# A change to a kernel

A Trainium2 kernel in raw Bass. Each change is traced through the code before it is run; then its result is given, and at the end why.

## The inputs

From the reference program:

~~~python
D_MODEL = 1024
BATCH = 1
SEQ = 256
DEPTH = 4
N_MIXERS = 3
N_MLA_LAYERS = (DEPTH + 2) // 3
N_SWA_LAYERS = (DEPTH + 1) // 3
N_FOX_LAYERS = DEPTH // 3
BLOCK = 128
NEG_INF = -1e30
RMS_EPS = 1e-6
LN_EPS = 1e-5
DEEPNORM_ALPHA = (2 * DEPTH) ** 0.25
DEEPNORM_BETA = (8 * DEPTH) ** -0.25
MLA_HEADS = 16
MLA_NOPE_DIM = 64
MLA_ROPE_DIM = 32
MLA_V_DIM = 64
MLA_Q_RANK = 384
MLA_KV_RANK = 256
ROPE_THETA = 10000.0
MLA_WIDTH = MLA_HEADS * MLA_V_DIM
MLA_IN = MLA_Q_RANK + MLA_KV_RANK + MLA_ROPE_DIM + MLA_WIDTH
SWA_Q_HEADS = 16
SWA_KV_HEADS = 4
SWA_GROUP = SWA_Q_HEADS // SWA_KV_HEADS
SWA_HEAD_DIM = 64
WINDOW = 128
SWA_WIDTH = SWA_Q_HEADS * SWA_HEAD_DIM
SWA_KV_WIDTH = SWA_KV_HEADS * SWA_HEAD_DIM
SWA_IN = 2 * SWA_WIDTH + 2 * SWA_KV_WIDTH
FOX_HEADS = 16
FOX_HEAD_DIM = 64
FOX_WIDTH = FOX_HEADS * FOX_HEAD_DIM
FOX_IN = 4 * FOX_WIDTH + FOX_HEADS
DEPTH_2 = 1
POOL_WINDOWS = (2, 4, 8, 16)
POOL_GROUPS = len(POOL_WINDOWS)
POOL_WIDTH = D_MODEL // 2
EPS = 1e-6
def setup_inputs(seed=0):
    out = dict(first_inputs(seed))
    for name, value in second_inputs(seed + 1).items():
        if name != "x":
            out[name + "_2"] = value
    return out
def setup_inputs(seed=0):
    import zlib
    import numpy as np
    out = dict(_drawn_inputs(seed))
    spreads = {}
    factors = {'mla_q_norm': 8.0,
     'mla_kv_norm': 8.0,
     'swa_sinks': 8.0,
     'b_ada_2': 4.449,
     'norm_mix_g_2': 8.0,
     'pool_scale_2': 3.227,
     'norm_ffn_g_2': 23.878,
     'norm_final_g_2': 7.813}
    for name, (base, spread) in spreads.items():
        noise = np.random.default_rng([zlib.crc32(name.encode()), seed]).standard_normal(out[name].shape)
        drawn = base * np.exp(spread * noise) if base else spread * noise
        out[name] = jnp.asarray(drawn.astype(out[name].dtype))
    for name, factor in factors.items():
        out[name] = (out[name] * factor).astype(out[name].dtype)
    return out
~~~

## The kernel

This version passes the check below. Parts that the changes do not touch are left out, as marked.

~~~python
import concourse.bass as bass
import numpy as np
from concourse import mybir
from contextlib import ExitStack
F32 = mybir.dt.float32
F32R = mybir.dt.float32r
U32 = mybir.dt.uint32
ALU = mybir.AluOpType
ACT = mybir.ActivationFunctionType
AX = mybir.AxisListType
P = 128
S = 256
B = S // P
D = 1024
KD = D // P
DEPTH = 4
ALPHA = float((2 * DEPTH) ** 0.25)
LN_EPS = 1e-5
RMS_EPS = 1e-6
NEG = -1e30
HEADS = 16
HD = 64
Q_RANK, KV_RANK, ROPE = 384, 256, 32
MLA_DK = HD + ROPE
MLA_IN = Q_RANK + KV_RANK + ROPE + D
LATENT = Q_RANK + KV_RANK
MLA_GATE = LATENT + ROPE
SWA_KV = 4
SWA_GROUP = HEADS // SWA_KV
WINDOW = 128
MOBA_HEADS = 8
AW = MOBA_HEADS * HD
ROT = HD // 4
POOL_WINDOWS = (2, 4, 8, 16)
PG = len(POOL_WINDOWS)
PEER_HEADS = 8
GT = 4
NKEYS = 128
TOPK = 16
HK = PEER_HEADS * TOPK
COLS = 512
CK = 4
CHUNK = CK * COLS
PIECE = CHUNK // 2
PACE = 15
PK = CK // 2
RAW = 2
RING = 4
PAIRS = 2
ADA_UNITS = 6 * D // COLS // DEPTH
ARENA = NKEYS * S
X_TOK = 22528
REST = X_TOK + B * D
KEPT = [("ident", P), ("iota", NKEYS), ("zeros", P)]
TABLES = KEPT + [("causal", 384), ("dist", 384), ("ones", S),
                 ("mcos", 32), ("msin", 32), ("bcos", 16), ("bsin", 16), ("headrow", HEADS)]
KEPT_W = sum(n for _, n in KEPT)
TABLE_W = sum(n for _, n in TABLES)
def rope_table(theta, dim, fn):
    inv = (np.float32(theta) ** (-np.arange(0, dim, 2, dtype=np.float32) / np.float32(dim))).astype(np.float32)
    ang = np.arange(S, dtype=np.float32)[:, None] * inv[None, :]
    return fn(ang).astype(np.float32).reshape(B, P, dim // 2).transpose(1, 0, 2).reshape(P, -1)
# ... lines 63 to 81 left out
def forget_rows():
    rows = np.zeros((P, 2, S), np.float32)
    for r in (0, HD):
        rows[r:r + HEADS, 0] = 1.0
        rows[r + 32:r + 32 + HEADS, 1] = 1.0
    return rows.reshape(P, 2 * S)
def pool_bands():
    out = np.zeros((PG, S, S), np.float32)
    for g, w in enumerate(POOL_WINDOWS):
        for t in range(S):
            lo = max(t + 1 - w, 0)
            out[g, lo:t + 1, t] = np.float32(1.0) / np.float32(min(t + 1, w))
            out[g, t, t] -= 1.0
    return np.ascontiguousarray(out.reshape(PG, B, P, S).transpose(2, 1, 0, 3)).reshape(P, B * PG * S)
class Unit:
    def __init__(self, plan, kind, dst, how, ktiles=KD, cols=COLS, pieces=0, k0=0, col0=0, tiles=4, width=P, pair=None):
        self.kind, self.dst, self.how = kind, dst, how
        self.ktiles, self.cols, self.pieces, self.k0, self.col0 = ktiles, cols, pieces, k0, col0
        self.tiles, self.width = tiles, width
        self.n = len(plan)
        self.pair = self.n % PAIRS if pair is None else pair
# ... lines 103 to 113 left out
COPY2 = [("act", "copy"), ("dve", "copy")]
# ... lines 115 to 117 left out
def build(nc, x_in, stream, table_in, bands_in, ln_in, mla_norm_in, sinks_in, wf_in, bf_in, c_in, bada_in, g2_in,
          pool_w_in, pool_scale_in, aug_in, keys_in, x_spill, mod_rows, out):
    n_chunks = stream.shape[0]
    with ExitStack() as ctx:
        def sb(name, shape, dt=F32):
            return ctx.enter_context(nc.sbuf_tensor(name, shape, dt))
        def sem(name):
            return ctx.enter_context(nc.semaphore(name))
# ... lines 126 to 135 left out
        scratch = sb("scratch", [P, 6 * 384])
# ... lines 137 to 150 left out
        banks = ctx.enter_context(nc.psum_tensor("banks", [P, 8, COLS], F32))
        def const(name):
            names = [n for n, _ in TABLES]
            a = sum(n for _, n in TABLES[:names.index(name)])
            n = dict(TABLES)[name]
            if a < KEPT_W:
                return kept[:, a:a + n]
            return arena[:, REST + a - KEPT_W:REST + a - KEPT_W + n]
        def cut(at, *dims):
            n = int(np.prod(dims))
            v = arena[:, at:at + n]
            if len(dims) == 1:
                return v
            names = "abc"[:len(dims)]
            spec = {names[k]: dims[k] for k in range(1, len(dims))}
            return v.rearrange(f"p ({' '.join(names)}) -> p {' '.join(names)}", **spec)
        def bank_of(unit, part):
            return banks[:, 2 * unit.pair + part, :]
        ident = const("ident")
        x_tok = cut(X_TOK, B, D)
        ln_gb = cut(28928, 2, D)
# ... lines 172 to 180 left out
        moba = dict(mod=cut(0, 6, D), h=cut(6144, B, D), u=cut(8192, B, AW), q=cut(9216, B, AW), k=cut(10240, B, AW),
                    v=cut(11264, B, AW), gates=cut(12288, B, 2 * D), qT=cut(16384, 4, S), kT=cut(17408, 4, S),
                    o=cut(18432, B, AW), diffT=cut(20480, PG, S), m=cut(6144, B, D), pw=cut(26112, PG, P),
                    tmp=cut(27136, 4, MOBA_HEADS, 8), ps=cut(27392, PG),
                    bands=cut(29184, B, PG, S))
        peer = dict(h=cut(6144, B, D), qT=cut(8192, 2 * PEER_HEADS, S), keys=cut(12288, 2 * PEER_HEADS * NKEYS),
                    scores=cut(28672, B, 2 * PEER_HEADS, NKEYS), pick=cut(22528, B, 3, HK),
                    cand=cut(24576, PEER_HEADS, TOPK * TOPK), eq=cut(26624, PEER_HEADS, TOPK * TOPK))
        top = [scratch[:, 512 * n:512 * (n + 1)] for n in range(3)]
        sv, sif = (top[n].rearrange("p (b j k) -> p b j k", b=B, k=TOPK) for n in (0, 2))
        si = top[1].bitcast(U32).rearrange("p (b j k) -> p b j k", b=B, k=TOPK)
        cv = cut(23296, B, PEER_HEADS, TOPK)
        ci = arena[:, 23552:23808].bitcast(U32).rearrange("p (b h k) -> p b h k", b=B, h=PEER_HEADS)
        cpart = arena[:, 23808:24064].bitcast(U32).rearrange("p (a n) -> p a n", a=2)
        cpf = cut(24064, 2, HK)
        hidx = scratch[:, 1536:2304].rearrange("p (a t) -> p a t", a=3)
        hot1 = scratch[:, 0:512].rearrange("p (k t n) -> p k t n", k=2, t=GT)
        hot2 = scratch[:, 512:1536].rearrange("p (k t n) -> p k t n", k=2, t=GT)
        backT, x_end, gate2, final_gain, y_end = cut(0, KD, S), cut(2048, B, D), cut(4096, D), cut(5120, D), cut(6144, B, D)
        hidden = arena[:, :].rearrange("p (n t) -> p n t", t=S)
        plan = []
        def turn_units(dstT, tiles, width=P, how=COPY2, t_at=0):
            found = []
            for t0 in range(0, tiles, 4):
                n = min(4, tiles - t0)
                cuts = [(t_at + t0, t_at + t0 + min(n, 2))] + ([(t_at + t0 + 2, t_at + t0 + n)] if n > 2 else [])
                dst = [cut if dstT is None else dstT[0:width, cut[0]:cut[1]] for cut in cuts]
                found.append(Unit(plan, "turn", dst, how[:len(dst)], col0=t0, tiles=n, width=width))
            return found
        def split_turn_units(tiles, t_at=0):
            return turn_units(None, tiles, how=SPLIT2, t_at=t_at)
        def token_units(dst, width, how=COPY2, pieces=4, **k):
            return [Unit(plan, "token", [dst[:, b, c:min(c + COLS, width)] for b in range(B)], how,
                         cols=min(COLS, width - c), pieces=pieces, **k) for c in range(0, width, COLS)]
        def feature_units(dst, tiles, how=COPY2):
            return [Unit(plan, "feature", [dst[:, t:t + 2], dst[:, t + 2:t + 4]], how, pieces=4) for t in range(0, tiles, 4)]
        def residual_units():
            return [Unit(plan, "token", [x_tok[:, b, c:c + COLS] for b in range(B)],
                         [("dve", "residual")] * 2, pieces=4) for c in range(0, D, COLS)]
        def ada_units(l):
            return [Unit(plan, "own", [mod_row[0:1, n % 2]], [("dve", "add")], pieces=KD // PK)
                    for n in range(ADA_UNITS * l, ADA_UNITS * (l + 1))]
        layers = []
        for l in range(DEPTH):
            kind = ("mla", "swa", "fox")[l % 3]
            L = dict(kind=kind, l=l)
            L["xT"] = split_turn_units(KD)
            if kind == "mla":
# ... lines 229 to 235 left out
                L["oT"] = split_turn_units(KD)
            elif kind == "swa":
                L["q"] = feature_units(attn["qT"], KD, [("act", "scaled"), ("dve", "scaled")])
                L["kv"] = [Unit(plan, "mixed", [attn["kT"][:, 0:2], attn["v"][:, :, 0:256]], COPY2, pieces=4)]
                L["gate"] = token_units(attn["gate"], D, SILU2)
                L["ada"] = ada_units(l)
                L["oT"] = split_turn_units(KD)
            else:
                L["q"] = feature_units(attn["qT"], KD)
                L["f"] = [Unit(plan, "own", [forget[:, 0]], [("dve", "add_bias")])]
                L["k"] = feature_units(attn["kT"], KD)
                L["v"] = token_units(attn["v"], D)
# ... lines 248 to 252 left out
        M = dict(kind="moba", l=DEPTH)
# ... lines 254 to 258 left out
        M["gates"] = token_units(moba["gates"], 2 * D, SIGM2)
        M["diffT"] = [Unit(plan, "own", [moba["diffT"][:, 0:2], moba["diffT"][:, 2:4]], COPY2)]
        M["mixT"] = [Unit(plan, "own", [(0, 2), (2, 4)], [("both", "pool_scale")] * 2)]
        M["qT"] = turn_units(moba["qT"], 4)
        M["kT"] = turn_units(moba["kT"], 4)
        M["oT"] = split_turn_units(4, t_at=4)
        M["pool"] = [Unit(plan, "token", [moba["m"][:, b, c * COLS:(c + 1) * COLS] for b in range(B)], [("dve", "gate_pool")] * 2,
                          ktiles=4, pieces=2, col0=c) for c in range(2)]
        M["attn"] = [Unit(plan, "token", [moba["m"][:, b, c * COLS:(c + 1) * COLS] for b in range(B)], [("dve", "gate_attn")] * 2,
                          ktiles=4, pieces=2, k0=4, col0=c) for c in range(2)]
        M["mT"] = split_turn_units(KD)
        M["out"] = [Unit(plan, "token", [x_tok[:, b, c:c + COLS] for b in range(B)], [("dve", "gate1")] * 2, col0=c, pieces=4)
                    for c in range(0, D, COLS)]
        E = {}
        E["hT"] = split_turn_units(KD)
        E["q"] = feature_units(peer["qT"], 2 * PEER_HEADS)
        E["scores"] = [Unit(plan, "own", [peer["scores"][:, b, 4 * j:4 * j + 4] for b in range(B)], COPY2) for j in range(4)]
        E["pick"] = [Unit(plan, "turn", [hidx[:, 0:2], hidx[:, 2:3]], COPY2, tiles=3, pair=3)]
        kept_loaded = sem("kept_loaded")
        x_loaded, tables_loaded, ln_loaded, norm_loaded = sem("x_loaded"), sem("tables_loaded"), sem("ln_loaded"), sem("norm_loaded")
        spilled, keys_loaded, end_loaded = sem("spilled"), sem("keys_loaded"), sem("end_loaded")
        piece_hi, piece_lo, hidden_hi, hidden_lo = sem("piece_hi"), sem("piece_lo"), sem("hidden_hi"), sem("hidden_lo")
        fox_loaded, moba_loaded, g2_loaded, aug_loaded = sem("fox_loaded"), sem("moba_loaded"), sem("g2_loaded"), sem("aug_loaded")
        chunk_landed = [sem(f"chunk_landed{s}") for s in range(RAW)]
        piece_used, unit_full = sem("piece_used"), sem("unit_full")
        evac_act, evac_dve = sem("evac_act"), sem("evac_dve")
        x_ready, x_half, h_half = sem("x_ready"), sem("x_half"), sem("h_half")
        ln_used = sem("ln_used")
        dve_order, act_order = sem("dve_order"), sem("act_order")
        var_ready, dev_ready = sem("var_ready"), sem("dev_ready")
        squares_ready, latent_ready, gate_silu = sem("squares_ready"), sem("latent_ready"), sem("gate_silu")
        q_roped, k_roped, k_built = sem("q_roped"), sem("k_roped"), sem("k_built")
        scores_full, scores_taken, max_ready = sem("scores_full"), sem("scores_taken"), sem("max_ready")
        probs_ready, probsT_full, probsT_ready = sem("probs_ready"), sem("probsT_full"), sem("probsT_ready")
        out_full, out_taken = sem("out_full"), sem("out_taken")
        f_abs, f_exp, aug_ready = sem("f_abs"), sem("f_exp"), sem("aug_ready")
        c_loaded, mod_stored, mod_loaded = sem("c_loaded"), sem("mod_stored"), sem("mod_loaded")
        bada_loaded = [sem(f"bada_loaded{s}") for s in range(2)]
        c_silu, c_rep, h_ready, merged_ready = sem("c_silu"), sem("c_rep"), sem("h_ready"), sem("merged_ready")
        eps_ready = sem("eps_ready")
        shifted_ready, exp_ready, pick_ready = sem("shifted_ready"), sem("exp_ready"), sem("pick_ready")
        a_taken = sem("a_taken")
        wf_split = sem("wf_split")
        key_matched = sem("key_matched")
        hot_ready, g_full, g_taken = sem("hot_ready"), sem("g_full"), sem("g_taken")
        back_copied, back_full, rms_ready, stored = sem("back_copied"), sem("back_full"), sem("rms_ready"), sem("stored")
        evac_sem = {"act": evac_act, "dve": evac_dve}
        def wait_full(eng, unit):
            if unit.pieces:
                eng.wait_ge(piece_used, unit.pieces_done)
            else:
                eng.wait_ge(unit_full, unit.fulls)
        def wait_put(eng, units):
            for e in ("act", "dve"):
                counts = [part[e] for u in units for part in u.part_count if e in part]
                if counts:
                    eng.wait_ge(evac_sem[e], max(counts))
        block = ctx.enter_context(nc.Block())
        n_pieces = 2 * n_chunks
        FIRST_U = n_pieces - 2 * NKEYS
        FIRST_V = n_pieces - NKEYS
        HALF = NKEYS // 2
        @block.sync
        def _(sp):
# ... lines 323 to 326 left out
            sp.dma_start(arena[:, REST:REST + TABLE_W - KEPT_W], table_in[:, KEPT_W:]).then_inc(tables_loaded, 16)
            with sp.Fori(1, n_chunks // RAW) as turn:
                for s in range(RAW):
                    sp.wait_ge(piece_lo, 2 * RAW * turn - 2 * RAW + 2 * s + 2)
                    sp.dma_start(raw[:, s], stream[RAW * turn + s]).then_inc(chunk_landed[s], 16)
            for b in range(B):
                sp.wait_ge(rms_ready, b + 1)
# ... lines 334 to 336 left out
        def _(pool):
            def load(dst, src, signal):
                pool.dma_start(dst, src).then_inc(signal, 16)
            def rows(src):
                return src.partition_broadcast(P)
            load(c_col[:, :], c_in, c_loaded)
            load(mla["g"], rows(mla_norm_in[0]), norm_loaded)
            load(ln_gb.rearrange("p a n -> p (a n)"), rows(ln_in[0]), ln_loaded)
            load(sink[:, :], rows(sinks_in), fox_loaded)
            load(wf[:, :, :], wf_in, fox_loaded)
            load(bf[:, :], bf_in, fox_loaded)
            def load_bias(n):
                load(mod_row[0:1, n % 2], bada_in[:, n * COLS:(n + 1) * COLS], bada_loaded[n % 2])
# ... lines 350 to 385 left out
        def _(pe):
            piece = [0]
            def bank_free(unit):
                if unit.n >= PAIRS and unit.pair < PAIRS:
                    wait_put(pe, [plan[unit.n - PAIRS]])
            def take_piece():
                pe.wait_ge(piece_lo, piece[0] + 1)
                s = piece[0] % RING
                return [w[:, s].rearrange("p (k n) -> p k n", n=COLS) for w in (w_hi, w_lo)]
            def drop_piece(mm):
                piece[0] += 1
                mm.then_inc(piece_used, 1)
            def parts_product(out, stationary, moving, first, last, **k):
                pe.matmul(out, stationary[0], moving[0], start=first, stop=False, **k)
                pe.matmul(out, stationary[0], moving[1], start=False, stop=False, **k)
                return pe.matmul(out, stationary[1], moving[0], start=False, stop=last, **k)
            def project(unit, late=()):
# ... lines 403 to 405 left out
                for _ in range(unit.pieces):
# ... lines 407 to 430 left out
                    drop_piece(mm)
            def turn(unit, src):
                bank_free(unit)
                for t in range(unit.tiles):
                    for b in range(B):
                        c = (unit.col0 + t) * unit.width
                        mm = pe.transpose(bank_of(unit, t // 2)[0:unit.width, (t % 2) * S + b * P:(t % 2) * S + (b + 1) * P],
                                          src[:, b, c:c + unit.width], ident)
                mm.then_inc(unit_full, 1)
            heads_done = [0]
            def ada_piece(units, i):
                u, first = units[i // (KD // PK)], i % (KD // PK) * PK
                if first == 0:
                    pe.wait_ge(c_rep, 1)
                    bank_free(u)
                w = take_piece()
                for k in range(first, first + PK):
                    mm = parts_product(bank_of(u, 0), [c[:, k:k + 1].broadcast_to([P, P]) for c in (c_hi, c_lo)],
                                       [x[:, k % PK] for x in w], k == 0, k == KD - 1)
                drop_piece(mm)
            def attention(heads, q, k, v, fox=False, ada=()):
                g0 = heads_done[0]
                def scores(h):
# ... lines 454 to 468 left out
                def turn_probs(h):
                    g = g0 + h
                    pe.wait_ge(probs_ready, g + 1)
                    if g >= 1:
                        pe.wait_ge(probsT_ready, g)
                    for c in range(3):
                        mm = pe.transpose(banks[:, 6, c * P:(c + 1) * P], probs[:, g % 2, c * P:(c + 1) * P], ident)
                    mm.then_inc(probsT_full, 1)
                def outputs(h):
                    g = g0 + h
                    pe.wait_ge(probsT_ready, g + 1)
                    if g >= 1:
                        pe.wait_ge(out_taken, g)
                    o = banks[:, 7, 0:2 * HD]
                    pt = probsT[:, g % 2]
                    pe.matmul(o[:, 0:HD], pt[:, 0:P], v(h, 0), start=True, stop=True, skip_group_check=True)
                    pe.matmul(o[:, HD:2 * HD], pt[:, P:2 * P], v(h, 0), start=False, stop=False, skip_group_check=True)
                    pe.matmul(o[:, HD:2 * HD], pt[:, 2 * P:3 * P], v(h, 1), start=False, stop=True,
                              skip_group_check=True).then_inc(out_full, 1)
                for i in range(heads + 2):
                    if i < heads:
# ... lines 490 to 499 left out
            for L in layers:
# ... lines 501 to 525 left out
                elif L["kind"] == "swa":
                    for i, u in enumerate(L["q"] + L["kv"] + L["gate"]):
                        project(u, L["xT"][1:] if i == 0 else ())
                    wait_put(pe, L["q"] + L["kv"])
                    def half(h):
                        return HD * (h // SWA_GROUP % 2)
                    attention(HEADS,
# ... lines 533 to 592 left out
            for u in M["oT"]:
                turn(u, moba["o"])
            wait_put(pe, M["mixT"])
            for u in M["pool"]:
# ... lines 597 to 601 left out
            for u in M["mT"]:
                turn(u, moba["m"])
            wait_put(pe, M["mT"][0:1])
            for i, u in enumerate(M["out"]):
                project(u, M["mT"][1:] if i == 0 else ())
            for c, u in enumerate(E["hT"]):
                pe.wait_ge(h_half, c + 3)
                turn(u, peer["h"])
            wait_put(pe, E["hT"][0:1])
            for i, u in enumerate(E["q"]):
# ... lines 612 to 614 left out
            for j4, u in enumerate(E["scores"]):
                bank_free(u)
                for b in range(B):
                    for j in range(4):
                        mm = pe.matmul(bank_of(u, b)[:, j * P:(j + 1) * P], peer["qT"][:, 4 * j4 + j, b * P:(b + 1) * P],
                                       peer["keys"][:, (4 * j4 + j) * NKEYS:(4 * j4 + j + 1) * NKEYS], start=(j == 0), stop=True,
                                       skip_group_check=True)
                mm.then_inc(unit_full, 1)
            assert piece[0] == FIRST_U and FIRST_U % RING == 0
            def first_table(j, s):
                pe.wait_ge(piece_lo, FIRST_U + j + s + 1)
                pe.wait_ge(a_taken, j + s + 1)
                w = [x[:, s].rearrange("p (k n) -> p k n", n=P) for x in (w_hi, w_lo)]
                for k in range(KD):
                    mm = parts_product(banks[:, s, 0:S], [x[:, k] for x in w], [xT_hi[:, k], xT_lo[:, k]], k == 0, k == KD - 1)
                mm.then_inc(piece_used, 1)
            def gates(m, s):
                pe.wait_ge(hot_ready, m + s + 1)
                pe.wait_ge(g_taken, m + s + 1)
                for t in range(GT):
                    mm = pe.matmul(banks[:, 4 + s % 2, t * HALF:(t + 1) * HALF], hot2[:, s % 2, t], hot1[:, s % 2, t],
                                   start=(t == 0), stop=True, skip_group_check=True)
                mm.then_inc(g_full, 1)
            def second_table(j, s):
                pe.wait_ge(piece_lo, FIRST_V + j + s + 1)
                pe.wait_ge(hidden_lo, j + s + 1)
                for d in range(KD):
                    mm = parts_product(banks[:, d // 2, (d % 2) * S:(d % 2 + 1) * S],
                                       [x[:, s, d * P:(d + 1) * P] for x in (w_hi, w_lo)], [xT_hi[:, s], xT_lo[:, s]],
                                       False, False, skip_group_check=True)
                mm.then_inc(piece_used, 1)
            wait_put(pe, E["scores"])
            with pe.Fori(0, HALF // RING) as i:
                for s in range(RING):
                    first_table(RING * i, s)
            pe.wait_ge(pick_ready, B)
            pe.wait_ge(out_taken, heads_done[0])
            pe.wait_ge(probsT_ready, heads_done[0])
            for u in E["pick"]:
                turn(u, peer["pick"].rearrange("p b a n -> p b (a n)"))
            with pe.Fori(0, HALF // RING) as i:
                for s in range(RING):
                    first_table(RING * i + HALF, s)
                    gates(RING * i, s)
            pe.wait_ge(a_taken, NKEYS + RING)
            for q in range(4):
                for half in range(2):
                    pe.matmul(banks[:, q, half * 2 * P:(half + 1) * 2 * P], const("zeros"), kept[:, 0:2 * P], start=(half == 0),
                              stop=True, skip_group_check=True)
            with pe.Fori(0, HALF // RING) as i:
                for s in range(RING):
# ... lines 666 to 671 left out
            for b in range(B):
                for d in range(KD):
                    mm = pe.transpose(banks[:, 4 + 2 * b + d // 4, (d % 4) * P:(d % 4 + 1) * P],
                                      backT[:, d, b * P:(b + 1) * P], ident)
                mm.then_inc(back_full, 1)
        @block.scalar
        def _(act):
            order = [0]
            def link(ins):
                order[0] += 1
                ins.then_inc(act_order, 1)
                act.wait_ge(act_order, order[0])
            done = [0]
            def split_piece(p, s):
                act.wait_ge(chunk_landed[s // 2], 4 * p + 16)
                act.activation(w_hi[:, s], raw[:, s // 2, (s % 2) * PIECE:(s % 2 + 1) * PIECE], ACT.Copy).then_inc(piece_hi, 1)
            def split_ahead(pieces):
                while done[0] < pieces + RING:
                    if done[0] >= RING:
                        act.wait_ge(piece_used, done[0] - RING + 1)
                    split_piece(done[0] // RING * RING, done[0] % RING)
                    done[0] += 1
            def evacuate(unit):
                split_ahead(unit.pieces_done - 1)
                evacuate_only(unit)
                split_ahead(unit.pieces_done)
            def evacuate_only(unit):
                for part, (engine, how) in enumerate(unit.how):
                    if engine == "dve":
                        continue
                    wait_full(act, unit)
                    dst = unit.dst[part]
                    if how == "split":
                        dst = xT_hi[:, dst[0]:dst[1]]
                    if how == "pool_scale":
                        act.wait_ge(moba_loaded, 48)
                        for t in range(2):
                            ins = act.activation(xT_hi[:, dst[0] + t], bank_of(unit, part)[:, t * S:(t + 1) * S], ACT.Copy,
                                                 scale=moba["ps"][:, dst[0] + t:dst[0] + t + 1])
                        ins.then_inc(evac_act, 1)
                        continue
                    n = int(np.prod(dst.shape[1:]))
                    src = bank_of(unit, part)[0:dst.shape[0], 0:n]
                    if len(dst.shape) == 3:
                        src = src.rearrange("p (a n) -> p a n", a=dst.shape[1])
                    if how == "scaled":
                        act.activation(dst, src, ACT.Copy, scale=HD ** -0.5).then_inc(evac_act, 1)
                        continue
                    fn = {"copy": ACT.Copy, "split": ACT.Copy, "silu": ACT.Silu, "sigmoid": ACT.Sigmoid}[how]
                    act.activation(dst, src, fn).then_inc(evac_act, 1)
            heads_done = [0]
            def attention(heads, kind, ada=()):
                g0 = heads_done[0]
                before = ada[0].pieces_done - KD // PK if ada else 0
                for i in range(heads + 1):
# ... lines 727 to 739 left out
                    if i >= 1:
                        g = g0 + i - 1
                        act.wait_ge(probsT_full, g + 1)
                        if g >= 2:
                            act.wait_ge(out_full, g - 1)
                        act.activation(probsT[:, g % 2], banks[:, 6, 0:384], ACT.Copy).then_inc(probsT_ready, 1)
                    if 1 <= i <= len(ada) * KD // PK:
                        split_ahead(before + i)
                heads_done[0] += heads
            def deviation(n, scale, eps, src):
                act.wait_ge(var_ready, n)
                act.activation(small[:, 0:B], src, ACT.Sqrt, bias=small[:, eps:eps + 1], scale=scale).then_inc(dev_ready, 1)
            root = 0
            act.wait_ge(eps_ready, 1)
# ... lines 754 to 803 left out
            def mean_square(x):
                for b in range(B):
                    ins = act.activation(moba["h"][:, b], x[:, b], ACT.Square, accum_out=small[:, 8 + b:9 + b])
                    if b == 0:
                        link(ins)
                link(ins)
                act.activation(small[:, 0:B], small[:, 8:8 + B], ACT.Sqrt, bias=small[:, 5:6], scale=1.0 / D).then_inc(dev_ready, 1)
# ... lines 811 to 821 left out
            def gelu(j, s):
                act.wait_ge(piece_used, FIRST_U + j + s + 1)
                split_piece(FIRST_U + j + RING, s)
                act.activation(hidden[:, bass.ds(j + s, 1)].rearrange("p a t -> p (a t)"), banks[:, s, 0:S],
                               ACT.Gelu).then_inc(a_taken, 1)
            def split_hidden(j, s):
                act.activation(xT_hi[:, s], hidden[:, bass.ds(j + s, 1)].rearrange("p a t -> p (a t)"), ACT.Copy).then_inc(hidden_hi, 1)
            def refill(j, s, pieces, rows):
                act.wait_ge(piece_used, FIRST_V + j + s + 1)
                if pieces:
                    split_piece(FIRST_V + j + RING, s)
                if rows:
                    split_hidden(j + RING, s)
# ... lines 835 to 861 left out
            act.wait_ge(piece_used, n_pieces)
            act.activation(backT[:, 0:4], banks[:, 0:2].rearrange("p q (a t) -> p (q a) t", a=2), ACT.Copy).then_inc(back_copied, 1)
            act.wait_ge(x_ready, DEPTH + 2)
            for b in range(B):
# ... lines 866 to 868 left out
        def _(dve):
            order = [0]
            def link(ins):
                order[0] += 1
                ins.then_inc(dve_order, 1)
                dve.wait_ge(dve_order, order[0])
            def note(ins):
                order[0] += 1
                ins.then_inc(dve_order, 1)
            def settle():
                dve.wait_ge(dve_order, order[0])
            done = [0]
            def split_rest(s):
                dve.tensor_tensor(w_lo[:, s], raw[:, s // 2, (s % 2) * PIECE:(s % 2 + 1) * PIECE], w_hi[:, s].bitcast(F32),
                                  ALU.subtract).then_inc(piece_lo, 1)
            def split_next():
                dve.wait_ge(piece_hi, done[0] + 1)
                split_rest(done[0] % RING)
                done[0] += 1
            def split_ahead(pieces):
                while done[0] < pieces + RING:
                    split_next()
            def evacuate(unit):
                split_ahead(unit.pieces_done - 1)
                evacuate_only(unit)
                split_ahead(unit.pieces_done)
            def evacuate_only(unit):
                for part, (engine, how) in enumerate(unit.how):
                    if engine == "act":
                        continue
                    wait_full(dve, unit)
                    dst = unit.dst[part]
                    bank = bank_of(unit, part)
                    if engine == "both":
                        dve.wait_ge(evac_act, unit.part_count[part]["act"])
                        lo, hi = dst
                        if how == "split":
                            ins = dve.tensor_tensor(xT_lo[:, lo:hi], bank[:, 0:(hi - lo) * S].rearrange("p (a n) -> p a n", a=hi - lo),
                                                    xT_hi[:, lo:hi].bitcast(F32), ALU.subtract)
                        else:
                            dve.wait_ge(moba_loaded, 48)
                            for t in range(2):
                                ins = dve.scalar_tensor_tensor(out=xT_lo[:, lo + t], in0=bank[:, t * S:(t + 1) * S],
                                                               scalar=moba["ps"][:, lo + t:lo + t + 1],
                                                               in1=xT_hi[:, lo + t].bitcast(F32), op0=ALU.mult, op1=ALU.subtract)
                        ins.then_inc(evac_dve, 1)
                        continue
                    n = int(np.prod(dst.shape[1:]))
                    src = bank[0:dst.shape[0], 0:n]
                    if len(dst.shape) == 3:
                        src = src.rearrange("p (a n) -> p a n", a=dst.shape[1])
                    if how == "copy":
                        ins = dve.tensor_copy(dst, src)
                    elif how == "scaled":
                        ins = dve.tensor_scalar(dst, src, HD ** -0.5, None, ALU.mult)
                    elif how == "residual":
                        ins = dve.scalar_tensor_tensor(out=dst, in0=dst, scalar=ALPHA, in1=src, op0=ALU.mult, op1=ALU.add)
                    elif how == "add_bias":
                        ins = dve.tensor_scalar(dst, src, bf[:, 0:1], None, ALU.add)
                    elif how == "add":
                        dve.wait_ge(bada_loaded[biases[0] % 2], 16 * (biases[0] // 2 + 1))
                        biases[0] += 1
                        ins = dve.tensor_tensor(dst, src, dst, ALU.add)
                    elif how == "gate_pool":
                        c = unit.col0 * COLS
                        ins = dve.tensor_tensor(dst, src, moba["gates"][:, part, c:c + COLS], ALU.mult)
                    elif how == "gate_attn":
                        dve.wait_ge(evac_dve, unit.part_count[part]["dve"] - 1)
                        c = D + unit.col0 * COLS
                        link(dve.tensor_tensor(gated[:, 0], src, moba["gates"][:, part, c:c + COLS], ALU.mult))
                        ins = dve.tensor_tensor(dst, dst, gated[:, 0], ALU.add)
                    elif how == "gate1":
                        dve.wait_ge(evac_dve, unit.part_count[part]["dve"] - 1)
                        link(dve.tensor_tensor(gated[:, 0], src, moba["mod"][:, 2, unit.col0:unit.col0 + COLS], ALU.mult))
                        ins = dve.tensor_tensor(dst, dst, gated[:, 0], ALU.add)
                    ins.then_inc(evac_dve, 1)
            heads_done = [0]
            biases = [0]
            gated = s_sb[:, :, :].rearrange("p a n -> p (a n)")[:, 0:COLS].unsqueeze(1)
            def attention(heads, kind, scale, o, gate, ada=()):
                g0 = heads_done[0]
                before = ada[0].pieces_done - KD // PK if ada else 0
                def head_rows(h):
                    if h >= 2:
                        dve.wait_ge(scores_full, g0 + h - 1)
                    r = HD * (h % 2)
                    dve.tensor_scalar(attn["aug"][r:r + 48, h % 2], aug[r:r + 48, 0], const("headrow")[r:r + 48, h:h + 1], None,
                                      ALU.mult).then_inc(aug_ready, 1)
                def scale_mask(h):
                    g = g0 + h
                    if kind == "fox" and h + 1 < heads:
                        head_rows(h + 1)
                    dve.wait_ge(scores_full, g + 1)
# ... lines 962 to 1007 left out
            def rotate(x1, x2, cos, sin, tmp, last):
                note(dve.tensor_tensor(tmp[0], x1, cos, ALU.mult))
                note(dve.tensor_tensor(tmp[1], x2, sin, ALU.mult))
                note(dve.tensor_tensor(tmp[2], x2, cos, ALU.mult))
                link(dve.tensor_tensor(tmp[3], x1, sin, ALU.mult))
                note(dve.tensor_tensor(x1, tmp[0], tmp[1], ALU.subtract))
                ins = dve.tensor_tensor(x2, tmp[2], tmp[3], ALU.add)
                link(ins)
                if last is not None:
                    dve.sem_inc(last, 1)
            root = [0]
            def inverse_root():
                root[0] += 1
                dve.wait_ge(dev_ready, root[0])
                link(dve.reciprocal(small[:, 2:4], small[:, 0:2]))
# ... lines 1023 to 1066 left out
            for L in layers:
# ... lines 1068 to 1070 left out
                if L["kind"] == "mla":
# ... lines 1072 to 1102 left out
                    if l == 0:
                        dve.wait_ge(c_silu, 1)
                        link(dve.tensor_copy(c_hi[:, :], c_col[:, :]))
                        dve.tensor_tensor(c_lo[:, :], c_col[:, :], c_hi[:, :].bitcast(F32), ALU.subtract).then_inc(c_rep, 1)
                        dve.wait_ge(fox_loaded, 48)
                        note(dve.tensor_scalar(neg_sink[:, :], sink[:, :], -1.0, None, ALU.mult))
                        link(dve.tensor_copy(wf_hi[:, :, :], wf[:, :, :]))
                        dve.tensor_tensor(wf_lo[:, :, :], wf[:, :, :], wf_hi[:, :, :].bitcast(F32), ALU.subtract).then_inc(wf_split, 1)
                    dve.wait_ge(gate_silu, l // 3 + 1)
                    attention(HEADS, "mla", float(MLA_DK ** -0.5), mla["o"], mla["h"][:, :, MLA_GATE:], L["ada"])
# ... lines 1113 to 1179 left out
            def pace(ops):
                paced[0] += ops
                while paced[0] >= PACE and done[0] < FIRST_U + RING + HALF:
                    paced[0] -= PACE
                    split_next()
            iota16 = const("iota")[:, 0:TOPK]
            for b in range(B):
                J = 2 * PEER_HEADS
# ... lines 1188 to 1217 left out
                for lo in (0, 8):
                    for h in range(PEER_HEADS):
                        note(dve.max(cv[:, b, h, lo:lo + 8], cand[:, h]))
                        pace(3)
                    settle()
                    for h in range(PEER_HEADS):
                        note(dve.max_index(ci[:, b, h, lo:lo + 8], cv[:, b, h, lo:lo + 8], cand[:, h]))
                        pace(3)
                    settle()
                    if lo == 0:
                        for h in range(PEER_HEADS):
                            note(dve.match_replace(cand[:, h], cv[:, b, h, 0:8], cand[:, h], -3.0e38))
                            pace(3)
                        settle()
                wide = [P, PEER_HEADS, TOPK]
                dve.tensor_tensor(peer_exp[:, b], cv[:, b], cv[:, b, :, 0:1].broadcast_to(wide), ALU.subtract).then_inc(shifted_ready, 1)
                flat = ci[:, b].rearrange("p h k -> p (h k)")
                note(dve.tensor_scalar(cpart[:, 0], flat, 4, None, ALU.logical_shift_right))
                link(dve.tensor_scalar(cpart[:, 1], flat, 15, None, ALU.bitwise_and))
                link(dve.tensor_copy(cpf, cpart))
                eq = peer["eq"].rearrange("p h (k a) -> p h k a", k=TOPK)
                for side in range(2):
                    at = cpf[:, side].rearrange("p (h k) -> p h k", k=TOPK)
                    link(dve.tensor_tensor(eq, at.unsqueeze(3).broadcast_to(full),
                                           iota16.unsqueeze(1).unsqueeze(1).broadcast_to(full), ALU.is_equal))
                    pace(22)
                    link(dve.tensor_tensor(eq, eq, index_halves[:, :, side].unsqueeze(2).broadcast_to(full), ALU.mult))
                    pace(22)
                    link(dve.tensor_reduce(peer["pick"][:, b, side].rearrange("p (h k) -> p h k", k=TOPK), eq, AX.X, ALU.add))
                    pace(22)
            while done[0] < FIRST_U + RING + HALF:
                split_next()
            for b in range(B):
                wide = [P, PEER_HEADS, TOPK]
                dve.wait_ge(exp_ready, b + 1)
                link(dve.tensor_reduce(small[:, 16 + 8 * b:24 + 8 * b], peer_exp[:, b], AX.X, ALU.add))
                link(dve.reciprocal(small[:, 16 + 8 * b:24 + 8 * b], small[:, 16 + 8 * b:24 + 8 * b]))
                dve.tensor_tensor(peer["pick"][:, b, 2].rearrange("p (h k) -> p h k", k=TOPK), peer_exp[:, b],
                                  small[:, 16 + 8 * b:24 + 8 * b].unsqueeze(2).broadcast_to(wide), ALU.mult).then_inc(pick_ready, 1)
            for u in E["pick"]:
                evacuate_only(u)
            wait_put(dve, E["pick"])
            def one_hot(half, m, s):
                picks = [hidx[:, side, bass.ds(GT * m + GT * s, GT)].unsqueeze(2) for side in range(3)]
                mine = [P, GT, HALF]
                keys = const("iota").unsqueeze(1)
                dve.tensor_tensor(hot2[:, s % 2], keys.broadcast_to([P, GT, NKEYS]), picks[1].broadcast_to([P, GT, NKEYS]), ALU.is_equal)
                dve.tensor_tensor(hot1[:, s % 2], keys[:, :, half * HALF:(half + 1) * HALF].broadcast_to(mine),
                                  picks[0].broadcast_to(mine), ALU.is_equal).then_inc(key_matched, 1)
                dve.wait_ge(key_matched, half * HALF + m + s + 1)
                dve.tensor_tensor(hot1[:, s % 2], hot1[:, s % 2], picks[2].broadcast_to(mine), ALU.mult).then_inc(hot_ready, 1)
            def gate_hidden(half, m, s):
                dve.wait_ge(g_full, half * HALF + m + s + 1)
                mine = hidden[:, half * HALF:(half + 1) * HALF, bass.ds(GT * m + GT * s, GT)]
                dve.tensor_tensor(mine, mine, banks[:, 4 + s % 2, 0:GT * HALF].rearrange("p (t n) -> p n t", t=GT),
                                  ALU.mult).then_inc(g_taken, 1)
            def rest_of_piece(p, s):
                dve.wait_ge(piece_hi, p + s + 1)
                split_rest(s)
            def rest_of_hidden(j, s):
                dve.wait_ge(hidden_hi, j + s + 1)
                dve.tensor_tensor(xT_lo[:, s], hidden[:, bass.ds(j + s, 1)].rearrange("p a t -> p (a t)"), xT_hi[:, s].bitcast(F32),
                                  ALU.subtract).then_inc(hidden_lo, 1)
            def gate_half(half, first_piece, rows):
                def step(i, s, more, ahead):
                    if more:
                        one_hot(half, RING * i, s + 1)
                    gate_hidden(half, RING * i, s)
                    rest_of_piece(first_piece + RING * i + RING, s)
                    if ahead:
                        rest_of_hidden(RING * i + RING, s)
                one_hot(half, 0, 0)
                with dve.Fori(0, HALF // RING - 1) as i:
                    for s in range(RING):
                        step(i, s, True, rows)
                for s in range(RING):
                    step(HALF // RING - 1, s, s < RING - 1, False)
            dve.sem_inc(g_taken, 2)
            dve.wait_ge(a_taken, HALF + RING)
            gate_half(0, FIRST_U + HALF, False)
            dve.wait_ge(a_taken, NKEYS + RING)
            for s in range(RING):
                rest_of_hidden(0, s)
            gate_half(1, FIRST_V, True)
            for s in range(RING):
                rest_of_hidden(HALF, s)
            with dve.Fori(0, HALF // RING - 1) as i:
                for s in range(RING):
                    rest_of_piece(FIRST_V + HALF + RING * i + RING, s)
                    rest_of_hidden(RING * i + HALF + RING, s)
            dve.wait_ge(piece_used, n_pieces)
            dve.tensor_copy(backT[:, 4:8], banks[:, 2:4].rearrange("p q (a t) -> p (q a) t", a=2)).then_inc(back_copied, 1)
            dve.wait_ge(end_loaded, 48)
            for b in range(B):
                dve.wait_ge(back_full, b + 1)
                flat = banks[:, 4 + 2 * b:6 + 2 * b].rearrange("p q n -> p (q n)")
                link(dve.tensor_tensor(y_end[:, b], flat, gate2, ALU.mult))
                link(dve.tensor_tensor(x_end[:, b], x_end[:, b], y_end[:, b], ALU.add))
# ... lines 1316 to 1320 left out
def lay_out(a):
    chunks = []
    def product(w, tiles=KD, cols=None):
        n = w.shape[1]
        for c in range(0, n, COLS):
            for k in range(0, tiles, CK):
                piece = np.zeros((P, CK, COLS), np.float32)
                part = w[k * P:min(k + CK, tiles) * P, c:c + COLS]
                piece[:, 0:part.shape[0] // P, 0:part.shape[1]] = part.reshape(-1, P, part.shape[1]).transpose(1, 0, 2)
                chunks.append(piece)
    def latent_up(w):
        for c in range(0, w.shape[1], 2 * COLS):
            chunks.append(w[:, c:c + 2 * COLS].reshape(2, P, 2, COLS).transpose(1, 2, 0, 3).reshape(P, CK, COLS))
    def ada_weights(l):
        n = ADA_UNITS * COLS
        product(a["w_ada_2"][0][:, l * n:(l + 1) * n])
    def mla_weights(j):
        product(a["mla_w_in"][j])
        product(a["mla_w_q_up"][j], 3)
        latent_up(a["mla_w_kv_up"][j])
        ada_weights(3 * j)
        product(a["mla_w_out"][j])
# ... lines 1343 to 1363 left out
def kernel(**inputs):
# ... lines 1365 to 1387 left out
    args = {name: nc.dram_tensor(name, value.shape, F32, kind="ExternalInput").ap() for name, value in arrays.items()}
    out = nc.dram_tensor("out", (1, S, D), F32, kind="ExternalOutput").ap()
    x_spill = nc.dram_tensor("x_spill", (P, B, D), F32, kind="Internal").ap()
    mod_rows = nc.dram_tensor("mod_rows", (1, 6 * D), F32, kind="Internal").ap()
# ... lines 1392 to 1395 left out
~~~

## The check

Each version is built for the chip and then run in the instruction-level simulator with its race detector on. The run must end, and the outputs must be finite and agree with the reference within bounds. A version can fail by a data race, a semaphore race, a deadlock, NaN or inf, wrong values, a read of memory that it has not written, or a refusal by the build. The simulator fills memory that was never written with NaN and refuses most reads of bytes that still belong to an earlier tile.

## Change 1, to the kernel above

~~~diff
--- before.py
+++ after.py
@@ -5,6 +5,7 @@
 F32 = mybir.dt.float32
 F32R = mybir.dt.float32r
 U32 = mybir.dt.uint32
+BF16 = mybir.dt.bfloat16
 ALU = mybir.AluOpType
 ACT = mybir.ActivationFunctionType
 AX = mybir.AxisListType
@@ -193,9 +194,12 @@
         ci = arena[:, 23552:23808].bitcast(U32).rearrange("p (b h k) -> p b h k", b=B, h=PEER_HEADS)
         cpart = arena[:, 23808:24064].bitcast(U32).rearrange("p (a n) -> p a n", a=2)
         cpf = cut(24064, 2, HK)
-        hidx = scratch[:, 1536:2304].rearrange("p (a t) -> p a t", a=3)
-        hot1 = scratch[:, 0:512].rearrange("p (k t n) -> p k t n", k=2, t=GT)
-        hot2 = scratch[:, 512:1536].rearrange("p (k t n) -> p k t n", k=2, t=GT)
+        picked = scratch[:, 0:640].bitcast(BF16).rearrange("p (a t) -> p a t", a=5)
+        hot2 = scratch[:, 640:1152].bitcast(BF16).rearrange("p (k t n) -> p k t n", k=2, t=GT)
+        hot1 = scratch[:, 1152:1920].bitcast(BF16).rearrange("p (k t c n) -> p k t c n", k=2, t=GT, c=3)
+        iota_half = scratch[:, 1920:1984].bitcast(BF16)
+        staged = scratch[:, 1984:2004].bitcast(BF16).rearrange("p (k a t) -> p k a t", k=2, a=5)
+        g_rest = scratch[:, 2048:2304]
         backT, x_end, gate2, final_gain, y_end = cut(0, KD, S), cut(2048, B, D), cut(4096, D), cut(5120, D), cut(6144, B, D)
         hidden = arena[:, :].rearrange("p (n t) -> p n t", t=S)
         plan = []
@@ -273,7 +277,7 @@
         E["hT"] = split_turn_units(KD)
         E["q"] = feature_units(peer["qT"], 2 * PEER_HEADS)
         E["scores"] = [Unit(plan, "own", [peer["scores"][:, b, 4 * j:4 * j + 4] for b in range(B)], COPY2) for j in range(4)]
-        E["pick"] = [Unit(plan, "turn", [hidx[:, 0:2], hidx[:, 2:3]], COPY2, tiles=3, pair=3)]
+        E["pick"] = [Unit(plan, "turn", [picked[:, 0:2], picked[:, 2:3]], [("act", "copy"), ("dve", "three_parts")], tiles=3, pair=3)]
         kept_loaded = sem("kept_loaded")
         x_loaded, tables_loaded, ln_loaded, norm_loaded = sem("x_loaded"), sem("tables_loaded"), sem("ln_loaded"), sem("norm_loaded")
         spilled, keys_loaded, end_loaded = sem("spilled"), sem("keys_loaded"), sem("end_loaded")
@@ -299,7 +303,7 @@
         shifted_ready, exp_ready, pick_ready = sem("shifted_ready"), sem("exp_ready"), sem("pick_ready")
         a_taken = sem("a_taken")
         wf_split = sem("wf_split")
-        key_matched = sem("key_matched")
+        stage_ready = sem("stage_ready")
         hot_ready, g_full, g_taken = sem("hot_ready"), sem("g_full"), sem("g_taken")
         back_copied, back_full, rms_ready, stored = sem("back_copied"), sem("back_full"), sem("rms_ready"), sem("stored")
         evac_sem = {"act": evac_act, "dve": evac_dve}
@@ -632,8 +636,9 @@
                 pe.wait_ge(hot_ready, m + s + 1)
                 pe.wait_ge(g_taken, m + s + 1)
                 for t in range(GT):
-                    mm = pe.matmul(banks[:, 4 + s % 2, t * HALF:(t + 1) * HALF], hot2[:, s % 2, t], hot1[:, s % 2, t],
-                                   start=(t == 0), stop=True, skip_group_check=True)
+                    for part in range(3):
+                        mm = pe.matmul(banks[:, 4 + s % 2, t * HALF:(t + 1) * HALF], hot2[:, s % 2, t], hot1[:, s % 2, t, part],
+                                       start=(t == 0 and part == 0), stop=(part == 2), skip_group_check=True)
                 mm.then_inc(g_full, 1)
             def second_table(j, s):
                 pe.wait_ge(piece_lo, FIRST_V + j + s + 1)
@@ -919,6 +924,11 @@
                         src = src.rearrange("p (a n) -> p a n", a=dst.shape[1])
                     if how == "copy":
                         ins = dve.tensor_copy(dst, src)
+                    elif how == "three_parts":
+                        link(dve.tensor_copy(picked[:, 2], src[:, 0]))
+                        link(dve.tensor_tensor(g_rest, src[:, 0], picked[:, 2], ALU.subtract))
+                        link(dve.tensor_copy(picked[:, 3], g_rest))
+                        ins = dve.tensor_tensor(picked[:, 4], g_rest, picked[:, 3], ALU.subtract)
                     elif how == "scaled":
                         ins = dve.tensor_scalar(dst, src, HD ** -0.5, None, ALU.mult)
                     elif how == "residual":
@@ -1256,16 +1266,20 @@
                                   small[:, 16 + 8 * b:24 + 8 * b].unsqueeze(2).broadcast_to(wide), ALU.mult).then_inc(pick_ready, 1)
             for u in E["pick"]:
                 evacuate_only(u)
+            note(dve.tensor_copy(iota_half, const("iota")))
+            settle()
             wait_put(dve, E["pick"])
+            def stage(m, s):
+                dve.tensor_copy(staged[:, s % 2], picked[:, :, bass.ds(GT * m + GT * s, GT)]).then_inc(stage_ready, 1)
             def one_hot(half, m, s):
-                picks = [hidx[:, side, bass.ds(GT * m + GT * s, GT)].unsqueeze(2) for side in range(3)]
-                mine = [P, GT, HALF]
-                keys = const("iota").unsqueeze(1)
-                dve.tensor_tensor(hot2[:, s % 2], keys.broadcast_to([P, GT, NKEYS]), picks[1].broadcast_to([P, GT, NKEYS]), ALU.is_equal)
-                dve.tensor_tensor(hot1[:, s % 2], keys[:, :, half * HALF:(half + 1) * HALF].broadcast_to(mine),
-                                  picks[0].broadcast_to(mine), ALU.is_equal).then_inc(key_matched, 1)
-                dve.wait_ge(key_matched, half * HALF + m + s + 1)
-                dve.tensor_tensor(hot1[:, s % 2], hot1[:, s % 2], picks[2].broadcast_to(mine), ALU.mult).then_inc(hot_ready, 1)
+                dve.wait_ge(stage_ready, half * HALF + m + s + 1)
+                mine = staged[:, s % 2]
+                for t in range(GT):
+                    dve.tensor_scalar(hot2[:, s % 2, t], iota_half, mine[:, 1, t:t + 1], None, ALU.is_equal)
+                    for part in range(3):
+                        ins = dve.tensor_scalar(hot1[:, s % 2, t, part], iota_half[:, half * HALF:(half + 1) * HALF], mine[:, 0, t:t + 1],
+                                                mine[:, 2 + part, t:t + 1], ALU.is_equal, ALU.mult)
+                ins.then_inc(hot_ready, 1)
             def gate_hidden(half, m, s):
                 dve.wait_ge(g_full, half * HALF + m + s + 1)
                 mine = hidden[:, half * HALF:(half + 1) * HALF, bass.ds(GT * m + GT * s, GT)]
@@ -1279,19 +1293,23 @@
                 dve.tensor_tensor(xT_lo[:, s], hidden[:, bass.ds(j + s, 1)].rearrange("p a t -> p (a t)"), xT_hi[:, s].bitcast(F32),
                                   ALU.subtract).then_inc(hidden_lo, 1)
             def gate_half(half, first_piece, rows):
-                def step(i, s, more, ahead):
+                def step(i, s, more, further, ahead):
                     if more:
                         one_hot(half, RING * i, s + 1)
                     gate_hidden(half, RING * i, s)
+                    if further:
+                        stage(RING * i, s + 2)
                     rest_of_piece(first_piece + RING * i + RING, s)
                     if ahead:
                         rest_of_hidden(RING * i + RING, s)
+                stage(0, 0)
+                stage(0, 1)
                 one_hot(half, 0, 0)
                 with dve.Fori(0, HALF // RING - 1) as i:
                     for s in range(RING):
-                        step(i, s, True, rows)
+                        step(i, s, True, True, rows)
                 for s in range(RING):
-                    step(HALF // RING - 1, s, s < RING - 1, False)
+                    step(HALF // RING - 1, s, s < RING - 1, s < RING - 2, False)
             dve.sem_inc(g_taken, 2)
             dve.wait_ge(a_taken, HALF + RING)
             gate_half(0, FIRST_U + HALF, False)
~~~

### Trace

1. The diff, in order.
   - A `BF16` name is added.
   - `hidx`, `hot1` and `hot2` are replaced in `scratch` by `picked`, `hot2`, `hot1`, `iota_half`, `staged` and `g_rest`.
   - `E["pick"]` puts parts into `picked[:, 0:2]` (ACT copy) and `picked[:, 2:3]` (DVE `three_parts`), in banks 6 and 7.
   - `key_matched` becomes `stage_ready`.
   - `gates` issues 12 bf16 matmuls into bank `4 + s % 2`.
   - `three_parts` makes four DVE instructions.
   - `iota_half` is filled. `stage` is new, and `one_hot` becomes 16 `tensor_scalar` instructions.
   - `gate_half` gains `further` and two leading stages.

2. Extents. `scratch` has 2304 fp32 columns.
   - `picked`: 640 words = 1280 halves = 5*256, columns 0:640.
   - `hot2`: 512 words = 1024 halves = 2*4*128, ending at 1152.
   - `hot1`: 768 words = 1536 halves = 2*4*3*64, ending at 1920.
   - `iota_half`: 64 words = 128 halves.
   - `staged`: 20 words = 40 halves = 2*5*4, ending at 2004.
   - `g_rest`: 2048:2304.
   
   No two views overlap, nothing leaves the tensor, and it does not grow.

3. Does writing `picked` over columns 0:640 destroy live `sv` (0:512) or `si` (512:1024)? ACT and DVE write there after `unit_full` of the pick turn. PE turns only after `pe.wait_ge(pick_ready, B)`, and `pick_ready` comes from the last multiply of each b. All selection operations precede it on the in-order DVE, through `note` and `settle` or through `link`. `peer_exp` has its definition left out, but its last read is the instruction that raises `pick_ready`, after `exp_ready`. An alias inside `scratch` would therefore be dead too. `iota_half` and `g_rest` are written after the same wait.

4. Pick evacuation. With `pair=3` the tiles t=0,1 lie in bank 6 and t=2 in bank 7, so ACT reads bank 6 and DVE reads bank 7, with no shared bank. The ACT source is 512 columns seen as [128, 2, 256], matching `picked[:, 0:2]`. Indices 0..127 fit bf16's 8 significant bits exactly. In the DVE part n = 256, `src` is [128, 1, 256] and `src[:, 0]` is [128, 256]. The chain is hi, `g_rest`, mid, low. The first three instructions are each linked before their reader. The last carries `evac_dve` once, as `COPY2` did, and the engine pair is still act then dve, so `part_count` has no printed reason to change. Only one input of each subtraction is in PSUM, and all writes go to SBUF. `g_rest` is written before it is read.

5. Precision. Three bf16 pieces of 8 bits carry about 24 bits of the gate value, so the third rounding is negligible. `is_equal` yields 1.0 or 0.0 in the fp32 ALU, and the product with a bf16 scalar is exactly a bf16 value. PE adds the three products in fp32, so the result is at least as close as before.

6. Accumulation bits in `gates`. At t=0, part=0, `start` clears the bank's bits and overwrites columns 0:64. Parts 1 and 2 have `start=False` and add, since the bits of 0:64 are set. At t=1, part=0 meets clear bits in 64:128 and overwrites, then parts 1 and 2 add. At t=3 the columns are 192:256. The Trainium skill's PSUM page allows exactly this, `first_mm` only on the first matmul and later groups in disjoint columns. `g_full` sits on the twelfth matmul, and matmuls complete in program order. Both operands are bf16, with 128 stationary and 64 moving columns. Closed.

7. `stage_ready` counts.
   - Half 0: stages 0 and 1 give 1 and 2. `one_hot` 0 waits 1.
   - Step k=0: `one_hot` 1 waits 2, `gate_hidden` 0, stage 2 gives 3.
   - Middle, k=30 (i=7, s=2): `one_hot` 31 waits 32, then stage 32 gives 33.
   - Loop end, k=59: stage 61 gives 62.
   - Tail: k=60 and 61 stage 62 and 63, giving 64. k=62 issues `one_hot` 63, which waits 64. k=63 issues neither.
   - Half 1 starts at 64, and its `one_hot` 0 waits 64+1, reached by its own first stage.
   
   The last token slice is 252:256. There is no missing increment and no later-issued one is needed. All increments come from one in-order engine, so no wait depends on which of several engines increments first.

8. Can stage k+2 overwrite `staged[:, k%2]` while `one_hot` k still reads it? Stage k+2 follows `gate_hidden` k, which waits for `g_full` k+1. PE raised that after `hot_ready` k+1, carried by the last instruction of `one_hot` k. At the half boundary, slot 1 was last read by `one_hot` 63, and `gate_hidden` 63 has waited for 64. `one_hot` k+1 reads the other slot. Ordered throughout.

9. Can `one_hot` k+1 overwrite operands PE is reading? It writes slot (k+1)%2, last used by `gates` k-1, and `gate_hidden` k-1 already waited for `g_full` k. For k=0 the slot is fresh. At half 1, `one_hot` 64 follows `gate_hidden` 63. Ordered.

10. Removing `key_matched` removes the wait between compare and multiply. That read-after-write has gone, because both operations sit in one instruction. The sixteen instructions write disjoint bytes: 4 rows of `hot2` and 12 of `hot1`. Only the last carries `hot_ready`. The skill gives ScalarE and VectorE queues as strict FIFO, and the next DVE operation starts after the pipe empties, so the earlier fifteen have landed when it completes.

11. Operand legality. `mine[:, 0, t:t+1]` and `mine[:, 2 + part, t:t+1]` are [128, 1] bf16 pointer scalars. The skill's Vector page permits a scalar at its own 2-byte dtype, with two scalars sharing it, and these do. Odd bf16 offsets satisfy element alignment. The run-time offset stays in the `stage` copy, while the scalars have fixed addresses. No reduction writes bf16, and matmul output stays fp32. The narrowing `bitcast` of a contiguous slice gives consistent shapes, though whether the builder accepts it is not decided by a printed line.

12. First reads. `iota_half` is written from `const("iota")` and settled before any `one_hot`. The five rows of `picked` come from ACT (0, 1) and DVE (2, 3, 4), and `wait_put(dve, E["pick"])` covers both before the first `stage`. The leading stages do not wait on PE, and PE's `g_taken` credit of 2 is unchanged, so no cycle arises.

13. No fault was found. The riskiest access is the rewrite of `staged` by stage k+2, closed by `dve.wait_ge(g_full, half * HALF + m + s + 1)` in `gate_hidden`. What remains is possible builder strictness over bf16 scalars or views. The forecast is a pass.

Verdict before the run: it passes the check (chance of passing: 84 in 100).

### Result

The version passed the check. It also gave the right result on a Trainium2 chip.

## Why change 1 passed

A near version failed with a data race:

~~~text
RaceCondition: Single-core race (core 0)
WRITE(scratch) without proper synchronization with prior op READ(scratch) which is DVE instruction #1419, but this WRITE is only synchronized with DVE instructions through #1418.
Prior Instruction I-10659 : DVE TensorScalarPtr wait:S[stage_ready]>=1 out=[dt.bfloat16@scratch_set+1280:[[4608, 128], [1, 128]]] in=[dt.bfloat16@scratch_set+3840:[[4608, 128], [1, 128]], dt.bfloat16@scratch_set+3972:[[4608, 128], [1, 1]]] op0=AluOpType.is_equal reverse0=False op1=AluOpType.bypass reverse1=False apply_transpose=False is_tensor_scalar_addr=False is_scalar_tensor_tensor=False is_tensor_tensor_scan=False negate_second_output=False 
[cut]
~~~

From that version to this one:

~~~diff
--- before.py
+++ after.py
@@ -1297,7 +1297,7 @@
                     if more:
                         one_hot(half, RING * i, s + 1)
+                    gate_hidden(half, RING * i, s)
                     if further:
                         stage(RING * i, s + 2)
-                    gate_hidden(half, RING * i, s)
                     rest_of_piece(first_piece + RING * i + RING, s)
                     if ahead:
~~~

The easiest place to break is the reuse of the two `staged` slots. `stage(RING * i, s + 2)` rewrites slot `s % 2`, which the `tensor_scalar` instructions of `one_hot` s read as pointer scalars. In the version that passed, `gate_hidden(half, RING * i, s)` stands before it. Its `dve.wait_ge(g_full, half * HALF + m + s + 1)` needs the matmuls of `gates` s, which wait on `hot_ready`, and that is raised by the last instruction of `one_hot` s. So every read of the slot has completed before the rewrite.

In the near version `stage` comes before `gate_hidden`, so no such wait separates the readers from the write. The message names a WRITE to `scratch` that is synchronized with DVE instructions only through #1418, against READ #1419. That reader is a `TensorScalarPtr` that waited `stage_ready>=1` and reads its scalar in `staged`: the first compare of `one_hot` 0. The write is stage 2: its own instruction is cut from the message, but it is the first write after that compare to bytes the compare reads, and nothing rewrites `iota_half`, its other input.

The rule comes from the message: the checker does not accept queue order on DVE as ordering between a read and a later write of the same bytes. It wants a semaphore wait that covers the reader, or an explicit drain.

The trace in hindsight. The forecast was right. Step 8 decided it: it followed `g_full` back through `hot_ready` to `one_hot` k and covered the half boundary, and step 13 named the same access as the riskiest.

Step 10 is weak in one of its grounds: besides "strict FIFO" it closes fifteen unsignalled instructions on the pipe emptying, while the Trainium skill's Vector page warns that the DRAIN is not a data-visibility fence. The pass shows that the checker accepts one `hot_ready` increment on the last of the sixteen for PE; it settles nothing further about DRAIN.

Recounted: extents end at 640, 1152, 1920, 1984, 2004 and 2304; `stage_ready` reaches 64 per half. Step 4 has one false detail: it says one input of each subtraction is in PSUM, but the second subtraction reads `g_rest` and `picked[:, 3]`, both in SBUF. The limit of one PSUM input still holds. Step 5's "at least as close as before" has no printed ground, and the pass shows only that the values stay within the bounds. 

Step 11 left the bf16 `bitcast` open, and step 13 the bf16 scalars. The result settles both.

To carry over. When a double-buffered staging copy feeds later instructions on the same DVE queue, check that a semaphore wait covering the slot's last reader, or an explicit drain, stands before the rewrite; here moving `stage` ahead of `gate_hidden` was enough to lose it.
